# A change to a kernel

A Trainium2 kernel in Tile. Each change is traced through the code before it is run; then its result is given, and at the end why.

## The inputs

From the reference program:

~~~python
D_MODEL = 1024
BATCH = 1
SEQ = 512
DEPTH = 2
N_EVEN = (DEPTH + 1) // 2
N_ODD = DEPTH // 2
POOL_WINDOWS = (2, 4, 8, 16)
N_POOL_GROUPS = len(POOL_WINDOWS)
POOL_DIM = D_MODEL // 2
POOL_GROUP = POOL_DIM // N_POOL_GROUPS
HEAD_DIM = 64
N_HEADS = (D_MODEL // 2) // HEAD_DIM
N_KV_HEADS = 2
GQ = N_HEADS // N_KV_HEADS
Q_DIM = N_HEADS * HEAD_DIM
KV_DIM = N_KV_HEADS * HEAD_DIM
WINDOW = 128
BLOCK = 128
ROPE_THETA = 10000.0
MIX_IN_DIM = POOL_DIM + Q_DIM + 2 * KV_DIM
MIX_OUT_DIM = POOL_DIM + Q_DIM
MAX_POS_OFFSET = 1024
SSM_EXPAND = 2
SSM_D_INNER = SSM_EXPAND * D_MODEL
SSM_HEAD_DIM = 64
SSM_HEADS = SSM_D_INNER // SSM_HEAD_DIM
SSM_GROUPS = 8
SSM_STATE = 128
SSM_CONV = 4
SSM_CHUNK = 128
SSM_CONV_DIM = SSM_D_INNER + 2 * SSM_GROUPS * SSM_STATE
SSM_IN_DIM = SSM_D_INNER + SSM_CONV_DIM + SSM_HEADS
D_FF = 2816
FFN_CONV = 3
NORM_EPS = 1e-6
SSM_NORM_EPS = 1e-5
kernel_name = "hybrid_pool_swa_ssd_convffn"
~~~

The reference program's inputs, by name, type and shape:

~~~text
x: float32 [1, 512, 1024]
positions: int32 [1, 512]
norm_mix: float32 [2, 1024]
norm_ffn: float32 [2, 1024]
norm_final: float32 [1024]
mix_w_in: float32 [1, 1024, 1280]
pool_w: float32 [1, 4, 128, 128]
pool_scale: float32 [1, 512]
attn_sinks: float32 [1, 8]
mix_w_out: float32 [1, 1024, 1024]
ssm_w_in: float32 [1, 1024, 6176]
ssm_conv_w: float32 [1, 4, 4096]
ssm_conv_b: float32 [1, 4096]
ssm_dt_bias: float32 [1, 32]
ssm_A_log: float32 [1, 32]
ssm_D: float32 [1, 32]
ssm_norm: float32 [1, 2048]
ssm_w_out: float32 [1, 2048, 1024]
ffn_w_up: float32 [2, 1024, 5632]
ffn_conv_w: float32 [2, 3, 5632]
ffn_conv_b: float32 [2, 5632]
ffn_w_down: float32 [2, 2816, 1024]
~~~

## The kernel

This version passes the check below. Parts that the changes do not touch are left out, as marked.

~~~python
import math
from contextlib import ExitStack
import numpy as np
import concourse.bacc as bacc
import concourse.bass as bass
import concourse.tile as tile
from concourse import mybir
from concourse._compat import with_exitstack
from concourse.bass_utils import run_bass_kernel_spmd
F32 = mybir.dt.float32
F32R = mybir.dt.float32r
I32 = mybir.dt.int32
# ... lines 13 to 17 left out
P = 128
T = 512
NB = T // P
D = 1024
KD = D // P
# ... lines 23 to 26 left out
GROUPS = 8
POOL_WINDOWS = (2, 4, 8, 16)
EPS = 1e-6
SSM_EPS = 1e-5
C_NMIX = 0
C_NFFN = 16
C_NFIN = 32
C_PSC = 40
C_FW = 44
C_FB = C_FW + 2 * 3 * 44
C_SW = C_FB + 2 * 44
C_SB = C_SW + 4 * 32
C_SNW = C_SB + 32
C_SD = C_SNW + 16
NPAR = C_SD + 16
K_ID = 0
K_TRI = 128
K_ONE = 256
K_MASK = 384
K_INVF = 640
K_CNT = 641
# ... lines 48 to 54 stand in the diff
PI_C2 = 0.0019350051879882812
PI_C3 = 3.0199159795074593e-07
PI_LIM = 3.1415925
@with_exitstack
def trunk_kernel(ctx: ExitStack, tc: tile.TileContext, io):
    nc = tc.nc
    V, A, G, PE = nc.vector, nc.scalar, nc.gpsimd, nc.tensor
    cp = ctx.enter_context(tc.tile_pool(name="cp", bufs=1))
    wp = ctx.enter_context(tc.tile_pool(name="wp", bufs=2))
    sp = ctx.enter_context(tc.tile_pool(name="sp", bufs=2))
    tp = ctx.enter_context(tc.tile_pool(name="tp", bufs=2))
    pp = ctx.enter_context(tc.tile_pool(name="pp", bufs=2, space=PSUM))
    dp = ctx.enter_context(tc.tile_pool(name="dp", bufs=1, space=DRAM))
    uid = [0]
    def nm(s):
        uid[0] += 1
        return f"{s}{uid[0]}"
    def at(tag="A", dt=F32R):
        return sp.tile([P, T], dt, tag="A", name=nm("a"), bufs=16)
    def ct(dt=F32):
        return sp.tile([P, T], dt, tag="C", name=nm("c"), bufs=16)
    def bt(dt=F32R):
        return sp.tile([P, 4, T], dt, tag="B", name=nm("b"), bufs=4)
    def t2(tag, bufs, dt=F32):
        return tp.tile([P, T], dt, tag=tag, name=nm(tag), bufs=bufs)
    def mm():
        return pp.tile([P, T], F32, tag="mm", name=nm("mm"), bufs=4)
    def aux():
        return pp.tile([P, T], F32, tag="aux", name=nm("ax"), bufs=2)
    def yps2():
        return pp.tile([P, 2, T], F32, tag="yp", name=nm("yp"), bufs=1)
    x = cp.tile([P, KD, T], F32, name="x")
    par = cp.tile([P, NPAR], F32, name="par")
    con = cp.tile([P, NCON], F32, name="con")
    row = cp.tile([P, 72], F32, name="row")
    nc.sync.dma_start(par[:, :C_NFFN], io["par"][:, :C_NFFN])
    nc.sync.dma_start(x[:, 0, :], io["xT"][:, 0, :])
    idle = t2("sq", 2)
    V.memset(idle[:], 1.0)
    first = tp.tile([P, 1], F32, tag="first", name="first", bufs=1)
    V.memset(first[:], 1.0)
    A.activation(first[:], first[:], AF.Copy)
    ips = aux()
    for _ in range(WARMUP):
        PE.matmul(ips[:], lhsT=idle[:, P : 2 * P], rhs=idle[:], start=True, stop=True)
    ident = con[:, K_ID : K_ID + P]
    tri = con[:, K_TRI : K_TRI + P]
    swap = con[:, K_ROT : K_ROT + P]
    ones = con[:, K_ONE : K_ONE + P]
    def pc(c):
        return par[:, c : c + 1]
    def load_split(src, kt=8, cols=P):
        w = wp.tile([P, 8, P], F32, tag="w", name=nm("w"), bufs=3)
        h = wp.tile([P, 8, P], F32R, tag="wh", name=nm("wh"), bufs=3)
        l = wp.tile([P, 8, P], F32R, tag="wl", name=nm("wl"), bufs=3)
        nc.sync.dma_start(w[:, :kt, :cols], src)
        A.activation(h[:, :kt, :cols], w[:, :kt, :cols], AF.Copy)
        V.tensor_tensor(out=l[:, :kt, :cols], in0=w[:, :kt, :cols],
                        in1=h[:, :kt, :cols].bitcast(F32), op=ALU.subtract)
        return h, l
    def gemm(ps, ws, kt, rh, rl, first=True, last=True, ts=slice(0, T)):
        h, l = ws
        for k in range(kt):
# ... lines 118 to 123 stand in the diff
                               op0=ALU.mult, op1=ALU.subtract)
    class Stat:
        def __init__(self, count, width=T, lanes=(G,), late=0):
            self.n, self.w, self.lanes, self.late = 0, width, lanes, count - late
            self.parts = []
        def add(self, src):
            w = self.w
            lane = self.n % len(self.lanes)
            self.n += 1
            if len(self.parts) <= lane or self.n > self.late:
                sq = t2("X" if self.n > self.late + 1 else "sacc", 2)
                A.activation(sq[:, :w], src, AF.Square)
                self.parts.append(sq)
            else:
# ... lines 138 to 145 stand in the diff
                    PE.matmul(ps[:, c : c + 1], lhsT=part[:, c * P : (c + 1) * P], rhs=ones[:, 0:1],
                              start=i == 0, stop=i == len(self.parts) - 1)
            sm = tp.tile([P, 4, NB], F32, tag="rt", name=nm("rt"), bufs=2)
            v, s, r, q = (sm[:, i, :nb] for i in range(4))
            V.tensor_scalar(v, ps[:, 0:nb], 1.0 / dim, eps, op0=ALU.mult, op1=ALU.add)
            A.activation(s, v, AF.Sqrt)
            V.reciprocal(r, s)
# ... lines 153 to 167 stand in the diff
        def split(self, k):
            h, l = at(), at()
            split_scaled(x[:, k, :], pc(self.wcol0 + k), h[:], l[:])
            self.hs.append(h[:])
            self.ls.append(l[:])
        def square(self, k):
            self.stat.add(x[:, k, :])
        def tile(self, k):
            self.split(k)
            self.square(k)
    def add_residual(n, ps, rb=None):
        if rb is not None:
            t = t2("p", 3)
            V.tensor_tensor(out=t[:], in0=ps[:], in1=rb[:], op=ALU.mult)
            V.tensor_tensor(out=x[:, n, :], in0=x[:, n, :], in1=t[:], op=ALU.add)
        else:
            V.tensor_tensor(out=x[:, n, :], in0=ps[:], in1=x[:, n, :], op=ALU.add)
    def scaled(ps, rb, out):
        V.tensor_tensor(out=out, in0=ps, in1=rb[:], op=ALU.mult)
    def conv(src, dst, taps, b):
        A.activation(dst, src, AF.Identity, scale=pc(taps[-1]), bias=pc(b))
        for s in range(1, len(taps)):
            V.scalar_tensor_tensor(out=dst[:, s:], in0=src[:, : T - s], scalar=pc(taps[-1 - s]),
                                   in1=dst[:, s:], op0=ALU.mult, op1=ALU.add)
    def finish_out(down, nj, kh, kl):
        H = T // 2
        warm = tp.tile([P, 1], F32, tag="warm", name="warm", bufs=1)
        A.activation(warm[:], ones[:, 0:1], AF.Sqrt)
        ws = []
        for n in range(KD):
            w = wp.tile([P, 8, P], F32, tag="w", name=nm("w"), bufs=3)
            nc.sync.dma_start(w[:, :nj, :], down[n])
            hl = []
            for q in range(2):
                h, l = ((ct(F32R) if n >= KD // 2 else at()).rearrange("p (k m) -> p k m", k=4) for _ in range(2))
                wq = w[:, 4 * q : 4 * q + 4, :]
                A.activation(h, wq, AF.Copy)
                V.tensor_tensor(out=l, in0=wq, in1=h.bitcast(F32), op=ALU.subtract)
                hl.append((h, l))
            ws.append(hl)
        def run(ts):
            w = ts.stop - ts.start
            stat = Stat(KD, w, late=1)
            for n in range(KD):
                ps = mm()
                for q in range(2):
                    gemm(ps[:, :w], ws[n][q], 4, kh[4 * q :], kl[4 * q :], first=q == 0, last=q == 1, ts=ts)
                V.tensor_tensor(out=x[:, n, ts], in0=ps[:, :w], in1=x[:, n, ts], op=ALU.add)
                stat.add(x[:, n, ts])
            return stat
        body, rest = slice(0, H), slice(H, T)
        rb, _ = run(body).finish(D, EPS)
        stat = run(rest)
        for k in range(KD):
            V.scalar_tensor_tensor(out=x[:, k, body], in0=x[:, k, body], scalar=pc(C_NFIN + k),
                                   in1=rb[:, :H], op0=ALU.mult, op1=ALU.mult)
            nc.sync.dma_start(io["out"][k * P : (k + 1) * P, body], x[:, k, body])
        os = [tp.tile([P, 4, H], F32, tag="X", name=nm("o"), bufs=2) for _ in range(2)]
        for k in range(KD):
            A.activation(os[k // 4][:, k % 4, :], x[:, k, rest], AF.Copy, scale=pc(C_NFIN + k))
        pb, _ = stat.finish(D, EPS, copy=False)
        out = io["out"].rearrange("(k p) t -> p k t", p=P)
        for k in range(0, KD, 2):
            o = os[k // 4][:, k % 4 : k % 4 + 2, :]
            V.tensor_tensor(out=o, in0=o, in1=pb[:, :H].unsqueeze(1).to_broadcast([P, 2, H]), op=ALU.mult)
            nc.sync.dma_start(out[:, k : k + 2, rest], o)
    def ffn(layer, cur, nxt):
        rb, _ = cur.stat.finish(D, EPS)
        up, down = io["wup"], io["wdn"]
        for part, (j0, nj) in enumerate(FF_PARTS):
            kh, kl = [], []
            if part % 2 == 0 and layer == 0 or part % 2 == 1 and layer == 1:
                for j in range(nj):
                    kh.append(ct(F32R)[:])
                    kl.append(ct(F32R)[:])
            else:
                for q in range((nj + 3) // 4):
                    h4, l4 = bt(), bt()
                    for i in range(min(4, nj - 4 * q)):
                        kh.append(h4[:, i, :])
                        kl.append(l4[:, i, :])
            for jj in range(nj):
                j = j0 + jj
                cc = []
                for half in range(2):
                    f = half * NF + j
                    ws = load_split(up[layer, f])
                    ps = mm()
                    gemm(ps[:], ws, KD, cur.hs, cur.ls)
                    p = t2("p", 3)
                    scaled(ps[:], rb, p[:])
                    c = t2("acc", 3)
                    w0 = C_FW + layer * 132 + f
                    conv(p[:], c[:], (w0, w0 + 44, w0 + 88), C_FB + layer * 44 + f)
                    cc.append(c)
                u, g = cc
                A.activation(g[:], g[:], AF.Silu)
                V.tensor_tensor(out=u[:], in0=u[:], in1=g[:], op=ALU.mult)
                A.activation(kh[jj], u[:], AF.Copy)
                V.tensor_tensor(out=kl[jj], in0=u[:], in1=kh[jj].bitcast(F32), op=ALU.subtract)
            if part == len(FF_PARTS) - 1 and nxt is None:
                finish_out(down[layer, :, :, j0 : j0 + nj, :], nj, kh, kl)
                return
            for n in range(KD):
                ws = load_split(down[layer, n, :, j0 : j0 + nj, :], nj)
                ps = mm()
                gemm(ps[:], ws, nj, kh, kl)
# ... lines 275 to 281 stand in the diff
        phase, shift, sign = (con[:, K_PH + i : K_PH + i + 1] for i in range(3))
        V.tensor_copy(ang[:], pos[:])
        V.tensor_scalar(ang[:], ang[:], con[:, K_INVF : K_INVF + 1], 0.0, op0=ALU.mult, op1=ALU.add)
        V.tensor_scalar(n[:], ang[:], INV2PI, phase, op0=ALU.mult, op1=ALU.add)
        V.tensor_scalar(n[:], n[:], MAGIC, MAGIC, op0=ALU.add, op1=ALU.subtract)
        V.scalar_tensor_tensor(out=r[:], in0=n[:], scalar=-PI_C1, in1=ang[:], op0=ALU.mult, op1=ALU.add)
        V.scalar_tensor_tensor(out=r[:], in0=n[:], scalar=-PI_C2, in1=r[:], op0=ALU.mult, op1=ALU.add)
        V.scalar_tensor_tensor(out=r[:], in0=n[:], scalar=-PI_C3, in1=r[:], op0=ALU.mult, op1=ALU.add)
# ... lines 290 to 295 stand in the diff
            t = t2("L", 3)
            for head in range(2):
                nc.sync.dma_start(t[64 * head : 64 * head + 64, :], r[64 * half : 64 * half + 64, :])
            res.append(t)
        return res
# ... lines 301 to 331 stand in the diff
                G.tensor_copy(dst[:, :sh], src[:, :sh])
                G.tensor_tensor(out=dst[:, sh:], in0=src[:, sh:], in1=src[:, : T - sh], op=ALU.add)
# ... lines 334 to 381 stand in the diff
            V.tensor_tensor(out=es, in0=row[:, 64:72], in1=m, op=ALU.subtract)
            A.activation(es, es, AF.Exp)
            for i in range(8):
                si = sms[i][:, k0:]
                A.activation(si, si, AF.Exp, bias=neg[:, i : i + 1], accum_out=l[:, i : i + 1])
            V.tensor_tensor(out=l, in0=l, in1=es, op=ALU.add)
            V.reciprocal(r, l)
# ... lines 389 to 435 stand in the diff
        nc.sync.dma_start(wd[:], io["wdt"])
        wn = par[:, C_NMIX + 8 : C_NMIX + 16].unsqueeze(2).to_broadcast([P, KD, NH])
        V.tensor_tensor(out=wd[:], in0=wd[:], in1=wn, op=ALU.mult)
        dfm = mm()
        for k in range(KD):
            q = slice(k % 4 * NH, k % 4 * NH + NH)
            PE.matmul(dfm[q, :], lhsT=wd[:, k, :], rhs=x[:, k, :], start=k < 4, stop=k >= 4)
        dfs = t2("p", 3)
        A.activation(dfs[:], dfm[:], AF.Copy)
        dps = aux()
        for c in range(NB):
            PE.transpose(dps[:, c * P : (c + 1) * P], dfs[:, c * P : (c + 1) * P], ident)
        sd = cp.tile([P, 7, P], F32, name="sd")
        dt, av, acs, dec, dbc, e1, e2 = (sd[:, i, :] for i in range(7))
        def v3(a):
            return a.rearrange("p (c h) -> p c h", h=NH)
        V.reduce_sum(v3(dt), dps.rearrange("p (c q h) -> p c h q", c=NB, q=4), axis=AX.X)
        V.tensor_tensor(out=v3(dt), in0=v3(dt), in1=rt.unsqueeze(2).to_broadcast([P, NB, NH]), op=ALU.mult)
        V.tensor_tensor(out=v3(dt), in0=v3(dt), in1=row[:, 0:NH].unsqueeze(1).to_broadcast([P, NB, NH]),
                        op=ALU.add)
        A.activation(e1, dt, AF.Abs)
        A.activation(e1, e1, AF.Exp, scale=-1.0)
        V.tensor_scalar(e2, e1, 2.0, 0.0, op0=ALU.add, op1=ALU.add)
        V.reciprocal(e2, e2)
        V.tensor_tensor(out=e1, in0=e1, in1=e2, op=ALU.mult)
        V.tensor_tensor(out=e2, in0=e1, in1=e1, op=ALU.mult)
        V.tensor_scalar(av, e2, 1.0 / 17.0, 0.0, op0=ALU.mult, op1=ALU.add)
        for d in (15.0, 13.0, 11.0, 9.0, 7.0, 5.0, 3.0):
            V.scalar_tensor_tensor(out=av, in0=av, scalar=1.0 / d, in1=e2, op0=ALU.add, op1=ALU.mult)
        V.scalar_tensor_tensor(out=av, in0=av, scalar=1.0, in1=e1, op0=ALU.add, op1=ALU.mult)
        V.tensor_scalar(e1, dt, 0.0, 0.0, op0=ALU.max, op1=ALU.add)
        V.scalar_tensor_tensor(out=dt, in0=av, scalar=2.0, in1=e1, op0=ALU.mult, op1=ALU.add)
        ea = tp.tile([P, NH], F32, tag="ea", name="ea", bufs=1)
        A.activation(ea[:], row[:, NH : 2 * NH], AF.Exp)
        V.scalar_tensor_tensor(out=v3(av), in0=v3(dt), scalar=-1.0,
                               in1=ea[:].unsqueeze(1).to_broadcast([P, NB, NH]), op0=ALU.mult, op1=ALU.mult)
        ps = aux()
        PE.matmul(ps[:, 0:P], lhsT=tri, rhs=av, start=True, stop=True)
        PE.matmul(ps[:, P : 2 * P], lhsT=ones, rhs=av, start=True, stop=True)
        PE.matmul(ps[:, 2 * P : 3 * P], lhsT=av, rhs=tri, start=True, stop=True)
        V.tensor_copy(acs, ps[:, 0:P])
        V.tensor_tensor(out=dec, in0=ps[:, P : 2 * P], in1=acs, op=ALU.subtract)
        A.activation(dec, dec, AF.Exp)
        A.activation(dbc, ps[:, P : 2 * P], AF.Exp)
# ... lines 480 to 482 left out
        stat = Stat(16)
        y4 = [bt(F32) for _ in range(4)]
        yv = [y4[i // 4][:, i % 4, :] for i in range(16)]
        def project(t):
            ws = load_split(io["wsi"][t])
            ps = mm()
            gemm(ps[:], ws, KD, cur.hs, cur.ls)
            return ps
        def project_conv(t, dst):
            ps = project(t)
            p = t2("p", 3)
            scaled(ps[:], rb, p[:])
            c = t - 16
            conv(p[:], dst, tuple(C_SW + 32 * i + c for i in range(4)), C_SB + c)
            A.activation(dst, dst, AF.Silu)
        for g in range(GROUPS):
            zs, xs = [], []
            for i in range(2):
                ps = project(2 * g + i)
                z = ct()
                scaled(ps[:], rb, z[:])
                A.activation(z[:], z[:], AF.Silu)
# ... lines 505 to 512 left out
            pb = aux()
# ... lines 514 to 517 left out
            X = tp.tile([P, NB, 4, 64], F32, tag="X", name=nm("X"), bufs=2)
            XD = tp.tile([P, 3, 4, 64], F32, tag="XD", name=nm("XD"), bufs=1)
            dt4, dec4 = (v3(a)[:, :, 4 * g : 4 * g + 4].unsqueeze(3) for a in (dt, dec))
            for t in range(2):
# ... lines 522 to 524 left out
                hs = slice(2 * t, 2 * t + 2)
                V.tensor_tensor(out=X[:, :, hs, :], in0=px.rearrange("p (c h d) -> p c h d", c=NB, h=2),
                                in1=dt4[:, :, hs, :].to_broadcast([P, NB, 2, 64]), op=ALU.mult)
            G.tensor_tensor(out=XD[:], in0=X[:, 0:3], in1=dec4[:, 0:3].to_broadcast([P, 3, 4, 64]),
                            op=ALU.mult)
            pcb = aux()
            for c in range(NB):
                cs = slice(c * P, (c + 1) * P)
                PE.matmul(pcb[:, cs], lhsT=Bt[:, cs], rhs=Ct[:, cs], start=True, stop=True)
            cb = ct()
            V.tensor_tensor(out=cb.rearrange("p (c l) -> p c l", c=NB),
                            in0=pcb.rearrange("p (c l) -> p c l", c=NB),
                            in1=tri.unsqueeze(1).to_broadcast([P, NB, P]), op=ALU.mult)
            Y2 = yps2()
            Y = [Y2[:, t, :] for t in range(2)]
            prev = None
            for c in range(NB):
                cs = slice(c * P, (c + 1) * P)
                h0 = c * NH + 4 * g
                R = tp.tile([P, 4, P], F32, tag="R", name=nm("R"), bufs=3)
                nc.sync.dma_start(R[:], scr[h0 : h0 + 4, :].partition_broadcast(P))
                L = tp.tile([P, 4, P], F32, tag="L", name=nm("L"), bufs=3)
                for r in range(4):
                    V.tensor_scalar(L[:, r, :], R[:, r, :], acs[:, h0 + r : h0 + r + 1], 0.0,
                                    op0=ALU.subtract, op1=ALU.min)
                A.activation(L[:], L[:], AF.Exp)
                V.tensor_tensor(out=L[:], in0=L[:], in1=cb[:, cs].unsqueeze(1).to_broadcast([P, 4, P]),
                                op=ALU.mult)
                if c:
                    A.activation(R[:], R[:], AF.Exp)
                    G.tensor_tensor(out=R[:], in0=R[:], in1=Ct[:, cs].unsqueeze(1).to_broadcast([P, 4, P]),
                                    op=ALU.mult)
                yr = [Y2[(r % 2) * 64 : (r % 2) * 64 + 64, r // 2, cs] for r in range(4)]
                for r in range(4):
                    PE.matmul(yr[r], lhsT=X[:, c, r, :], rhs=L[:, r, :], start=True, stop=c == 0)
                if c:
                    for r in range(4):
                        PE.matmul(yr[r], lhsT=prev[:, r, :], rhs=R[:, r, :], start=False, stop=True)
                if c < NB - 1:
                    pst = aux()[:, :256].rearrange("p (r d) -> p r d", r=4)
                    PE.matmul(pst, lhsT=Bk[:, cs], rhs=XD[:, c], start=True, stop=True)
                    new = tp.tile([P, 4, 64], F32, tag="S", name=nm("S"), bufs=3)
                    if c == 0:
                        V.tensor_copy(new[:], pst)
                    else:
                        for r in range(4):
                            V.scalar_tensor_tensor(out=new[:, r, :], in0=prev[:, r, :],
                                                   scalar=dbc[:, h0 + r : h0 + r + 1], in1=pst[:, r, :],
                                                   op0=ALU.mult, op1=ALU.add)
                    prev = new
            for t in range(2):
                f = 2 * g + t
                V.scalar_tensor_tensor(out=yv[f], in0=xs[t][:], scalar=pc(C_SD + f), in1=Y[t],
                                       op0=ALU.mult, op1=ALU.add)
                V.tensor_tensor(out=yv[f], in0=yv[f], in1=zs[t][:], op=ALU.mult)
                stat.add(yv[f])
        kh, kl = [], []
        for f in range(16):
            h, l = (at(), at()) if f < 8 else (ct(F32R), ct(F32R))
            split_scaled(yv[f], pc(C_SNW + f), h[:], l[:])
            kh.append(h[:])
            kl.append(l[:])
        rb2 = None
        for n in range(KD):
            ps = mm()
            for half in range(2):
                ws = load_split(io["wso"][n, :, 8 * half : 8 * half + 8, :])
                gemm(ps[:], ws, 8, kh[8 * half :], kl[8 * half :], first=half == 0, last=half == 1)
            if rb2 is None:
                rb2, _ = stat.finish(2 * D, SSM_EPS)
# ... lines 595 to 631 stand in the diff
def _constants():
    c = np.zeros((P, NCON), np.float32)
    i = np.arange(P)
    c[:, K_ID : K_ID + P] = np.eye(P)
    c[:, K_TRI : K_TRI + P] = i[:, None] <= i[None, :]
    c[:, K_ROT : K_ROT + P] = np.eye(P)[i ^ 32]
    c[:, K_PH] = np.where(i < 64, 0.25, 0.0)
    c[:, K_PH + 1] = np.where(i < 64, 0.5 * math.pi, 0.0)
    c[:, K_PH + 2] = np.where((i >= 64) & (i % 64 < 32), -1.0, 1.0)
    c[:, K_ONE : K_ONE + P] = 1.0
    rel = i[:, None] + P - np.arange(2 * P)[None, :]
    c[:, K_MASK : K_MASK + 256] = np.where((rel >= 0) & (rel < P), 0.0, -1e30)
    inv = (10000.0 ** (-np.arange(0, 64, 2) / 64.0)).astype(np.float32)
    c[:, K_INVF] = inv[i % 32]
    t = np.arange(16)
    for g, w in enumerate(POOL_WINDOWS):
        c[:, K_CNT + 16 * g : K_CNT + 16 * (g + 1)] = w / np.minimum(t + 1, w)
    return c
def _tiled(w):
    k, n = w.shape
    return np.ascontiguousarray(w.reshape(k // P, P, n // P, P).transpose(2, 1, 0, 3))
def _cols(v):
    return v.reshape(-1, P).T
def _layout(i):
    i = {k: np.asarray(v) for k, v in i.items()}
    a = {}
    a["xT"] = np.ascontiguousarray(i["x"][0].T.reshape(KD, P, T).transpose(1, 0, 2))
    a["pos"] = np.ascontiguousarray(i["positions"].reshape(1, T))
# ... lines 660 to 662 left out
    a["wmi"] = _tiled(i["mix_w_in"][0][:, cols])
    wmo = _tiled(i["mix_w_out"][0][np.concatenate([np.arange(512), 512 + qcols])])
    a["wmo"] = np.ascontiguousarray(wmo.reshape(4, 2, P, 2, 4, P).transpose(3, 0, 2, 1, 4, 5).reshape(2, 4, P, 8, P))
    a["poolw"] = np.ascontiguousarray(i["pool_w"][0].transpose(1, 0, 2))
    wsi = i["ssm_w_in"][0]
    a["wsi"] = _tiled(wsi[:, : 6144])
    a["wdt"] = np.ascontiguousarray(wsi[:, 6144:].reshape(KD, P, NH).transpose(1, 0, 2))
# ... lines 670 to 672 left out
    par = [_cols(i["norm_mix"]), _cols(i["norm_ffn"]), _cols(i["norm_final"]), _cols(i["pool_scale"]),
           _cols(i["ffn_conv_w"]), _cols(i["ffn_conv_b"]), _cols(i["ssm_conv_w"]), _cols(i["ssm_conv_b"]),
           _cols(i["ssm_norm"]), _cols(np.repeat(i["ssm_D"].reshape(-1), 64))]
    a["par"] = np.ascontiguousarray(np.concatenate(par, axis=1))
    a["row"] = np.concatenate([i["ssm_dt_bias"].reshape(-1), i["ssm_A_log"].reshape(-1),
                               i["attn_sinks"].reshape(-1)]).reshape(1, 72)
    a["con"] = _constants()
    return a
def kernel(**inputs):
    arrays = _layout(inputs)
    nc = bacc.Bacc("TRN2", target_bir_lowering=False, num_devices=1)
    io = {k: nc.dram_tensor(k, v.shape, mybir.dt.from_np(v.dtype), kind="ExternalInput").ap()
          for k, v in arrays.items()}
    io["out"] = nc.dram_tensor("out", (D, T), F32, kind="ExternalOutput").ap()
    with tile.TileContext(nc, schedule_with_timeline_sim=True) as tc:
        trunk_kernel(tc, io)
    r = run_bass_kernel_spmd(nc, [arrays], core_ids=[0])
    return np.ascontiguousarray(r.results[0]["out"].T)[None]
~~~

## The check

Each version is built for the chip and then run in the instruction-level simulator with its race detector on. The run must end, and the outputs must be finite and agree with the reference within bounds. A version can fail by a data race, a semaphore race, a deadlock, NaN or inf, wrong values, a read of memory that it has not written, or a refusal by the build. The simulator fills memory that was never written with NaN and refuses most reads of bytes that still belong to an earlier tile. Tile gives a tile its slot at its first write; tiles of one tag take their slots in the order in which the code first writes them, while other ready work may be reordered; a deadlock over slots is found when the kernel is built.

## Change 1, to the kernel above

~~~diff
--- before.py
+++ after.py
@@ -48,7 +48,12 @@
 K_PH = K_CNT + 64
 K_ROT = K_PH + 3
 NCON = K_ROT + P
+PE_ENGINE = mybir.EngineType.PE
 WARMUP = 3
+HURRY = 3000
+SCORES_AT = ((56, 62), (66, 70), (75, 79), (88, 92))
+ATTEND_AT = ((84,), (95, 98), (102, 105), (108, 111))
+POOL_AT = (89, 85, 81, 76)
 INV2PI = 1.0 / (2.0 * math.pi)
 MAGIC = 12582912.0
 PI_C1 = 6.28125
@@ -118,6 +123,39 @@
             PE.matmul(ps, lhsT=h[:, k, :], rhs=rh[k][:, ts], start=first and k == 0, stop=False)
             PE.matmul(ps, lhsT=h[:, k, :], rhs=rl[k][:, ts], start=False, stop=False)
             PE.matmul(ps, lhsT=l[:, k, :], rhs=rh[k][:, ts], start=False, stop=last and k == kt - 1)
+    class Line:
+        def __init__(self, start=0):
+            self.n, self.steps, self.sides = start, [], []
+        def product(self, ws, kt, hs, ls, done, part=lambda w: w):
+            got = {}
+            def step(k):
+                if k == 0:
+                    got["ps"], got["ws"] = mm(), [part(w) for w in ws()]
+                gemm(got["ps"][:], [w[:, k : k + 1, :] for w in got["ws"]], 1, hs[k:], ls[k:],
+                     first=k == 0, last=k == kt - 1)
+                if k == kt - 1:
+                    done(got["ps"])
+            self.steps += [(lambda k=k: step(k)) for k in range(kt)]
+        def at(self, pos, fn):
+            self.sides.append((pos, len(self.sides), fn))
+        def run(self):
+            todo = sorted(self.sides, key=lambda s: s[:2])
+            for i, step in enumerate(self.steps):
+                while todo and todo[0][0] <= self.n + i:
+                    todo.pop(0)[2]()
+                step()
+            for _, _, fn in todo:
+                fn()
+    def ahead(loads):
+        ready = []
+        def more():
+            if loads:
+                ready.append(loads.pop(0)())
+        more()
+        def take():
+            more()
+            return ready.pop(0)
+        return take
     def split_scaled(src, wcol, h, l):
         A.activation(h, src, AF.Copy, scale=wcol)
         V.scalar_tensor_tensor(out=l, in0=src, scalar=wcol, in1=h.bitcast(F32),
@@ -138,8 +176,8 @@
                 sq, acc = t2("sq", 2), self.parts[lane]
                 A.activation(sq[:, :w], src, AF.Square)
                 self.lanes[lane].tensor_tensor(out=acc[:, :w], in0=acc[:, :w], in1=sq[:, :w], op=ALU.add)
-        def finish(self, dim, eps, copy=True):
-            w, nb = self.w, self.w // P
+        def sums(self, dim, eps):
+            nb = self.w // P
             ps = aux()
             for c in range(nb):
                 for i, part in enumerate(self.parts):
@@ -153,15 +191,21 @@
             V.scalar_tensor_tensor(out=q, in0=r, scalar=-0.5, in1=r, op0=ALU.mult, op1=ALU.mult)
             V.tensor_tensor(out=q, in0=q, in1=v, op=ALU.mult)
             V.scalar_tensor_tensor(out=r, in0=q, scalar=1.5, in1=r, op0=ALU.add, op1=ALU.mult)
+            return r
+        def spread(self, r, copy=True):
+            w, nb = self.w, self.w // P
             pb = aux()
             for c in range(nb):
                 PE.matmul(pb[:, c * P : (c + 1) * P], lhsT=r[:, c : c + 1].to_broadcast([P, P]), rhs=ident,
                           start=True, stop=True)
             if not copy:
-                return pb, r
+                return pb
             rb = t2("rb", 1)
             A.activation(rb[:, :w], pb[:, :w], AF.Copy)
-            return rb, r
+            return rb
+        def finish(self, dim, eps, copy=True):
+            r = self.sums(dim, eps)
+            return self.spread(r, copy), r
     class Next:
         def __init__(self, wcol0, lanes=(G,)):
             self.wcol0, self.stat, self.hs, self.ls = wcol0, Stat(KD, lanes=lanes), [], []
@@ -275,7 +319,7 @@
                 add_residual(n, ps)
                 if part == len(FF_PARTS) - 1:
                     nxt.tile(n)
-    def rope_tables(rb):
+    def rope_angles():
         pos = t2("p", 3, I32)
         nc.sync.dma_start(pos[:], io["pos"].partition_broadcast(P))
         ang, n, r = t2("acc", 3), t2("p", 3), t2("L", 3)
@@ -290,6 +334,8 @@
         V.tensor_scalar(r[:], r[:], shift, PI_LIM, op0=ALU.add, op1=ALU.min)
         V.tensor_scalar(r[:], r[:], -PI_LIM, 0.0, op0=ALU.max, op1=ALU.add)
         A.activation(r[:], r[:], AF.Sin, scale=sign)
+        return r
+    def rope_tables(r, rb):
         V.tensor_tensor(out=r[:], in0=r[:], in1=rb[:], op=ALU.mult)
         res = []
         for half in range(2):
@@ -301,31 +347,51 @@
     def mixer(cur, nxt, first_ps):
         poolw = tp.tile([P, 4, P], F32, tag="R", name="poolw", bufs=3)
         nc.sync.dma_start(poolw[:], io["poolw"])
-        rb, rt = cur.stat.finish(D, EPS)
         hp, lp, ha, la = bt(), bt(), bt(), bt()
-        def project(t):
-            if t < len(first_ps):
-                return first_ps[t]
-            ps = mm()
-            gemm(ps[:], load_split(io["wmi"][t]), KD, cur.hs, cur.ls)
-            return ps
-        def unrotated(t):
-            ps = project(t)
+        line = Line(2 * KD)
+        take = ahead([lambda t=t: load_split(io["wmi"][t]) for t in (2, 3, 4, 5, 9, 8, 7, 6)]
+                     + [lambda h=h, n=n: load_split(io["wmo"][h, n]) for h in range(2) for n in range(4)])
+        scale, tables, ub, po = {}, [], {}, {}
+        def unrotated(ps):
             f, s = ct(), ct()
             A.activation(f[:], ps[:], AF.Copy)
             for b in range(4):
                 G.dma_start(s[32 * b : 32 * b + 32, :], f[32 * (b ^ 1) : 32 * (b ^ 1) + 32, :])
             return f, s
         def rotate(f, s):
+            cos, sin = tables
             G.tensor_tensor(out=f[:], in0=f[:], in1=cos[:], op=ALU.mult)
             V.tensor_tensor(out=s[:], in0=s[:], in1=sin[:], op=ALU.mult)
             V.tensor_tensor(out=f[:], in0=f[:], in1=s[:], op=ALU.add)
-            return f
-        def pool(g, w):
-            ps = project(6 + g)
-            ub = ct()
-            scaled(ps[:], rb, ub[:])
-            src = ub
+        raw = [unrotated(first_ps[0])]
+        vf = t2("p", 3)
+        vt = tp.tile([P, 3, 4, 64], F32, tag="XD", name="vt", bufs=1).rearrange("p a b c -> p (a b c)")
+        A.activation(vf[:], first_ps[1][:], AF.Copy)
+        angles = rope_angles()
+        def sums():
+            scale["rt"] = cur.stat.sums(D, EPS)
+        def spread():
+            scale["rb"] = cur.stat.spread(scale["rt"])
+            tables.extend(rope_tables(angles, scale["rb"]))
+            rotate(*raw[0])
+        def values():
+            pv = aux()
+            for c in range(NB):
+                PE.transpose(pv[:, c * P : (c + 1) * P], vf[:, c * P : (c + 1) * P], ident)
+            for c in range(NB):
+                A.activation(vt[:, c * P : (c + 1) * P], pv[:, c * P : (c + 1) * P], AF.Copy,
+                             scale=scale["rt"][:, c : c + 1])
+        def query(ps):
+            raw.append(unrotated(ps))
+            if tables:
+                rotate(*raw[-1])
+            else:
+                late.append(raw[-1])
+        late = []
+        def pooled(g, ps):
+            ub[g] = t2("R", 3) if g >= 2 else ct()
+            scaled(ps[:], scale["rb"], ub[g][:])
+            src = ub[g]
             for m in range(g + 1):
                 sh = 1 << m
                 dst = t2("acc", 3)
@@ -334,48 +400,38 @@
                 src = dst
             V.tensor_tensor(out=src[:, :16], in0=src[:, :16],
                             in1=con[:, K_CNT + 16 * g : K_CNT + 16 * (g + 1)], op=ALU.mult)
-            V.scalar_tensor_tensor(out=ub[:], in0=src[:], scalar=1.0 / w, in1=ub[:],
+            V.scalar_tensor_tensor(out=ub[g][:], in0=src[:], scalar=1.0 / POOL_WINDOWS[g], in1=ub[g][:],
                                    op0=ALU.mult, op1=ALU.subtract)
-            po = aux()
-            PE.matmul(po[:], lhsT=poolw[:, g, :], rhs=ub[:], start=True, stop=True)
-            split_scaled(po[:], pc(C_PSC + g), hp[:, g, :], lp[:, g, :])
-        raw = [unrotated(0)]
-        ps = project(1)
-        vf, vt = t2("p", 3), ct()
-        A.activation(vf[:], ps[:], AF.Copy)
-        raw += [unrotated(t) for t in range(2, 6)]
-        cos, sin = rope_tables(rb)
-        k, *q = [rotate(*r) for r in raw]
-        for g in range(2):
-            pool(g, POOL_WINDOWS[g])
-        pv = aux()
-        for c in range(NB):
-            PE.transpose(pv[:, c * P : (c + 1) * P], vf[:, c * P : (c + 1) * P], ident)
-        for c in range(NB):
-            A.activation(vt[:, c * P : (c + 1) * P], pv[:, c * P : (c + 1) * P], AF.Copy, scale=rt[:, c : c + 1])
+        def pool_map(g):
+            ps = aux()
+            PE.matmul(ps[:], lhsT=poolw[:, g, :], rhs=ub[g][:], start=True, stop=True)
+            split_scaled(ps[:], pc(C_PSC + g), hp[:, g, :], lp[:, g, :])
         mask = con[:, K_MASK : K_MASK + 256]
-        def scores(n):
+        blocks = []
+        def scores(n, jj):
+            if jj == 0:
+                blocks.append(({}, tp.tile([P, 5, 8], F32, tag="st", name=nm("st"), bufs=3)))
+            sms, st = blocks[n]
             k0 = 0 if n else P
             keys = slice(n * P + k0 - P, (n + 1) * P)
-            sms = {}
-            st = tp.tile([P, 5, 8], F32, tag="st", name=nm("st"), bufs=3)
-            for jj in range(2):
-                ss = [mm().rearrange("p (j k) -> p j k", j=2) for _ in range(2)]
+            ss = yps2().rearrange("p s (j k) -> p s j k", j=2)
+            for j in range(2):
+                for p in range(2):
+                    rows = slice(64 * p, 64 * p + 64)
+                    PE.matmul(ss[:, p, j, k0:], lhsT=raw[1 + 2 * jj + j][0][rows, n * P : (n + 1) * P],
+                              rhs=raw[0][0][rows, keys], start=True, stop=True)
+            for p in range(2):
+                sm = (t2("p", 3) if n == 2 and jj else ct()).rearrange("p (j k) -> p j k", j=2)
                 for j in range(2):
-                    for p in range(2):
-                        rows = slice(64 * p, 64 * p + 64)
-                        PE.matmul(ss[p][:, j, k0:], lhsT=q[2 * jj + j][rows, n * P : (n + 1) * P],
-                                  rhs=k[rows, keys], start=True, stop=True)
-                for p in range(2):
-                    sm = ct().rearrange("p (j k) -> p j k", j=2)
-                    for j in range(2):
-                        i = 4 * p + 2 * jj + j
-                        V.tensor_tensor_reduce(out=sm[:, j, k0:], in0=ss[p][:, j, k0:], in1=mask[:, k0:],
-                                               scale=0.125, scalar=row[:, 64 + i : 65 + i], op0=ALU.add,
-                                               op1=ALU.max, accum_out=st[:, 0, i : i + 1])
-                        sms[i] = sm[:, j, :]
-            return sms, st
-        def soften(n, sms, st):
+                    i = 4 * p + 2 * jj + j
+                    V.tensor_tensor_reduce(out=sm[:, j, k0:], in0=ss[:, p, j, k0:], in1=mask[:, k0:],
+                                           scale=0.125, scalar=row[:, 64 + i : 65 + i], op0=ALU.add,
+                                           op1=ALU.max, accum_out=st[:, 0, i : i + 1])
+                    sms[i] = sm[:, j, :]
+            if jj:
+                soften(n)
+        def soften(n):
+            sms, st = blocks[n]
             k0 = 0 if n else P
             m, neg, l, es, r = (st[:, i, :] for i in range(5))
             V.tensor_scalar(neg, m, -1.0, 0.0, op0=ALU.mult, op1=ALU.add)
@@ -389,47 +445,73 @@
             for i in range(8):
                 si = sms[i][:, k0:]
                 G.tensor_scalar(si, si, r[:, i : i + 1], 0.0, op0=ALU.mult, op1=ALU.add)
-        def attend(n, sms):
-            k0 = 0 if n else P
+        def turn(n, i):
+            c0 = (0 if n else P) + i * P
+            pt = yps2()
+            for h in range(8):
+                PE.transpose(pt[:, h // 4, (h % 4) * P : (h % 4 + 1) * P], blocks[n][0][h][:, c0 : c0 + P], ident)
+            pT = tp.tile([P, 2, T], F32, tag="X", name=nm("pT"), bufs=2)
+            with tc.high_priority(offset=HURRY):
+                A.activation(pT[:], pt[:], AF.Copy)
+            po[n, i] = pT
+        def weigh(n, i):
             kbs = ([n - 1] if n else []) + [n]
-            o = aux()
-            for i, kb in enumerate(kbs):
-                c0 = k0 + i * P
-                pt = yps2()
-                for h in range(8):
-                    PE.transpose(pt[:, h // 4, (h % 4) * P : (h % 4 + 1) * P], sms[h][:, c0 : c0 + P], ident)
-                pT = tp.tile([P, 2, T], F32, tag="X", name=nm("pT"), bufs=2)
-                A.activation(pT[:], pt[:], AF.Copy)
-                for p in range(2):
-                    PE.matmul(o[p * 64 : p * 64 + 64, :], lhsT=vt[:, kb * P + p * 64 : kb * P + p * 64 + 64],
-                              rhs=pT[:, p, :], start=i == 0, stop=i == len(kbs) - 1)
+            if i == 0:
+                po[n] = aux()
+            o, kb = po[n], kbs[i]
+            for p in range(2):
+                PE.matmul(o[p * 64 : p * 64 + 64, :], lhsT=vt[:, kb * P + p * 64 : kb * P + p * 64 + 64],
+                          rhs=po[n, i][:, p, :], start=i == 0, stop=i == len(kbs) - 1)
+            if i < len(kbs) - 1:
+                return
             o4 = o.rearrange("p (j t) -> p j t", j=4)
             hh, ll = ha[:, :, n * P : (n + 1) * P], la[:, :, n * P : (n + 1) * P]
-            A.activation(hh, o4, AF.Copy)
-            V.tensor_tensor(out=ll, in0=o4, in1=hh.bitcast(F32), op=ALU.subtract)
-        def out_half(half, n2, h, l):
-            ws = load_split(io["wmo"][half, n2])
-            for i in range(2):
-                ps = mm()
-                gemm(ps[:], [w[:, 4 * i : 4 * i + 4, :] for w in ws], 4,
-                     [h[:, j, :] for j in range(4)], [l[:, j, :] for j in range(4)])
-                add_residual(2 * n2 + i, ps)
-                if half:
-                    nxt.tile(2 * n2 + i)
-        blocks = [scores(0)]
-        for n in range(NB):
-            if n + 1 < NB:
-                blocks.append(scores(n + 1))
-            soften(n, *blocks[n])
-            if n:
-                attend(n - 1, blocks[n - 1][0])
-        attend(NB - 1, blocks[NB - 1][0])
-        for g in range(2, 4):
-            pool(g, POOL_WINDOWS[g])
-        for n2 in range(4):
-            out_half(0, n2, hp, lp)
-        for n2 in range(4):
-            out_half(1, n2, ha, la)
+            with tc.high_priority(offset=HURRY):
+                A.activation(hh, o4, AF.Copy)
+                V.tensor_tensor(out=ll, in0=o4, in1=hh.bitcast(F32), op=ALU.subtract)
+        for j in range(4):
+            line.product(take, KD, cur.hs, cur.ls, query)
+        for g in range(3, -1, -1):
+            line.product(take, KD, cur.hs, cur.ls, lambda ps, g=g: pooled(g, ps))
+        pair, first = {}, {}
+        def out_ws(half, n):
+            if n % 2 == 0:
+                pair[half] = take()
+            return [w[:, n % 2 * 4 : n % 2 * 4 + 4, :] for w in pair[half]]
+        def first_step(j, n):
+            if j == 3:
+                first[n] = mm(), out_ws(0, n)
+            ps, ws = first[n]
+            gemm(ps[:], [w[:, j : j + 1, :] for w in ws], 1, [hp[:, j, :]], [lp[:, j, :]], first=j == 3, last=j == 0)
+            if j == 0:
+                add_residual(n, ps)
+        line.steps += [(lambda j=j, n=n: first_step(j, n)) for j in range(3, -1, -1) for n in range(4)]
+        for n in range(4, KD):
+            line.product(lambda n=n: out_ws(0, n), 4, [hp[:, j, :] for j in range(4)],
+                         [lp[:, j, :] for j in range(4)], lambda ps, n=n: add_residual(n, ps))
+        def last(n, ps):
+            add_residual(n, ps)
+            nxt.tile(n)
+        for n in range(KD):
+            line.product(lambda n=n: out_ws(1, n), 4, [ha[:, j, :] for j in range(4)],
+                         [la[:, j, :] for j in range(4)], lambda ps, n=n: last(n, ps))
+        def rotate_late():
+            for r in late:
+                rotate(*r)
+        line.at(22, sums)
+        line.at(34, values)
+        line.at(36, spread)
+        line.at(36, rotate_late)
+        for n, places in enumerate(SCORES_AT):
+            for jj, pos in enumerate(places):
+                line.at(pos, lambda n=n, jj=jj: scores(n, jj))
+        for g, pos in enumerate(POOL_AT):
+            line.at(pos, lambda g=g: pool_map(g))
+        for n, places in enumerate(ATTEND_AT):
+            for i, pos in enumerate(places):
+                line.at(pos, lambda n=n, i=i: turn(n, i))
+                line.at(pos + 3, lambda n=n, i=i: weigh(n, i))
+        line.run()
     def ssm(cur, nxt):
         rb, rt = cur.stat.finish(D, EPS)
         wd = wp.tile([P, KD, NH], F32, tag="w", name="wd", bufs=3)
@@ -595,37 +677,38 @@
             add_residual(n, ps, rb2)
             nxt.tile(n)
     st = [Next(C_NMIX), Next(C_NFFN), Next(C_NMIX + 8), Next(C_NFFN + 8)]
-    raw, halves, first_ps = [], [], [mm(), mm()]
-    for t in range(2):
-        raw.append(wp.tile([P, 8, P], F32, tag="w", name=nm("w"), bufs=3))
-        halves.append([wp.tile([P, 8, P], F32R, tag=tag, name=nm(tag), bufs=3) for tag in ("wh", "wl")])
-    for k in range(KD):
-        if k:
-            nc.sync.dma_start(x[:, k, :], io["xT"][:, k, :])
-        if k in (0, 1, 3, 4):
-            i = (0, 1, 3, 4).index(k)
-            t, ks = i % 2, slice(4 * (i // 2), 4 * (i // 2) + 4)
-            nc.sync.dma_start(raw[t][:, ks, :], io["wmi"][t][:, ks, :])
-    for k in range(KD):
-        if k % 4 == 0:
-            ks = slice(k, k + 4)
+    with tc.manual_schedule(engines={PE_ENGINE}):
+        raw, halves, first_ps = [], [], [mm(), mm()]
+        for t in range(2):
+            raw.append(wp.tile([P, 8, P], F32, tag="w", name=nm("w"), bufs=3))
+            halves.append([wp.tile([P, 8, P], F32R, tag=tag, name=nm(tag), bufs=3) for tag in ("wh", "wl")])
+        for k in range(KD):
+            if k:
+                nc.sync.dma_start(x[:, k, :], io["xT"][:, k, :])
+            if k in (0, 1, 3, 4):
+                i = (0, 1, 3, 4).index(k)
+                t, ks = i % 2, slice(4 * (i // 2), 4 * (i // 2) + 4)
+                nc.sync.dma_start(raw[t][:, ks, :], io["wmi"][t][:, ks, :])
+        for k in range(KD):
+            if k % 4 == 0:
+                ks = slice(k, k + 4)
+                for t in range(2):
+                    (h, l), w = halves[t], raw[t]
+                    if t:
+                        A.activation(h[:, ks, :], w[:, ks, :], AF.Copy)
+                    else:
+                        V.tensor_copy(h[:, ks, :], w[:, ks, :])
+                    V.tensor_tensor(out=l[:, ks, :], in0=w[:, ks, :], in1=h[:, ks, :].bitcast(F32), op=ALU.subtract)
+            st[0].split(k)
             for t in range(2):
-                (h, l), w = halves[t], raw[t]
-                if t:
-                    A.activation(h[:, ks, :], w[:, ks, :], AF.Copy)
-                else:
-                    V.tensor_copy(h[:, ks, :], w[:, ks, :])
-                V.tensor_tensor(out=l[:, ks, :], in0=w[:, ks, :], in1=h[:, ks, :].bitcast(F32), op=ALU.subtract)
-        st[0].split(k)
-        for t in range(2):
-            gemm(first_ps[t][:], [w[:, k : k + 1, :] for w in halves[t]], 1, st[0].hs[k:], st[0].ls[k:],
-                 first=k == 0, last=k == KD - 1)
-    for k in range(KD):
-        st[0].square(k)
-    nc.sync.dma_start(con[:], io["con"])
-    nc.sync.dma_start(par[:, C_NFFN:], io["par"][:, C_NFFN:])
-    nc.sync.dma_start(row[:], io["row"].partition_broadcast(P))
-    mixer(st[0], st[1], first_ps)
+                gemm(first_ps[t][:], [w[:, k : k + 1, :] for w in halves[t]], 1, st[0].hs[k:], st[0].ls[k:],
+                     first=k == 0, last=k == KD - 1)
+        for k in range(KD):
+            st[0].square(k)
+        nc.sync.dma_start(con[:], io["con"])
+        nc.sync.dma_start(par[:, C_NFFN:], io["par"][:, C_NFFN:])
+        nc.sync.dma_start(row[:], io["row"].partition_broadcast(P))
+        mixer(st[0], st[1], first_ps)
     ffn(0, st[1], st[2])
     ssm(st[2], st[3])
     ffn(1, st[3], None)
~~~

### Trace

**1. Hunks in order.**
- Constants: PE_ENGINE, HURRY, SCORES_AT, ATTEND_AT and POOL_AT are added.
- `Line` and `ahead` are added. `Line` numbers steps and runs side functions before the step at their position. `ahead` keeps one weight load in front.
- `Stat.finish` is split into `sums` and `spread` (tags aux, rt, rb).
- `rope_tables` is split: `rope_angles` builds r in tag L and `rope_tables` scales it.
- `mixer` becomes a `Line(2 * KD)`. `vt` moves to tag XD, pool inputs 2 and 3 to tag R, scores to tag yp, and two score tiles of block 2 to tag p.
- `turn` and `weigh` replace `attend`. Half 0 of the output runs four products interleaved over four mm banks.
- The main part places the first products and `mixer` under `tc.manual_schedule(engines={PE_ENGINE})`.

**2. Position map.** `self.n` stays 16. Four query products of 8 steps take 16..47. Pool products g = 3, 2, 1, 0 take 48..55, 56..63, 64..71 and 72..79. The 16 `first_step` calls take 80..95: j=3 at 80..83, j=2 at 84..87, j=1 at 88..91, j=0 at 92..95. Half 0 for n=4..7 takes 96..111. Half 1 takes 112..143. A side at position p is emitted just before step p.

**3. `sums` and `spread`: are the values made before use?** `sums` at 22 sets `scale["rt"]`, and `values` at 34 reads it. `spread` at 36 sets `rb` and `tables`. Queries finishing at 23 and 31 find `tables` empty and go to `late`. `rotate_late` at 36 has a later insertion index than `spread`, so it runs after it. Queries at 39 and 47 rotate at once. `late = []` is bound before any query runs. The first pool read of `rb` is at 55. Order holds.

**4. Weights.** `take` gives 2, 3, 4, 5, 9, 8, 7, 6, then eight wmo loads. Half 0 takes at n=0, 2, 4, 6 and half 1 likewise, so 16 loads match 16 takes. At 82 two pairs are live and one load is ahead, which fits the three buffers of tags w, wh and wl.

**5. Pool maps against `first_step`.** hp[:, 3] is written by the map at 76 and read at 80. hp[:, 2] is written at 81 and read at 84; hp[:, 1] at 85, read at 88; hp[:, 0] at 89, read at 92. Every write precedes its read in code. Tag R holds poolw, ub[3] and ub[2], which is three of three.

**6. mm banks around step 80.** There are four buffers. The g=0 product takes one at 72, and its reader is `scaled(ps[:], scale["rb"], ub[g][:])` in `pooled(0)`, emitted at step 79. Then `if j == 3: first[n] = mm(), out_ws(0, n)` takes one bank each at 80, 81, 82 and 83. Each of those is held until its `add_residual` at 92..95. So step 83 needs the bank of the g=0 product, and that bank is free only after `scaled` into ub[0] has run. Can that op run before step 83?

**7. Tag C, 16 slots, when ub[0] is first written.** Allocations in code order:
- Five f and five s tiles come from `unrotated`. The s tiles are free after `rotate`. Each f is the key or a query. The key raw[0][0] is read by `scores` up to 92, raw[1] and raw[2] up to 88, raw[3] and raw[4] up to 92. Five slots stay held.
- Scores at 56, 62, 66, 70 and 75 take two `ct()` each, which is ten slots. Scores at 79 is n=2, jj=1 and uses `t2("p", 3)`.
- ub[1] at 71 takes one slot.

The total is 5 + 10 + 1 = 16. ub[0], being `ct()` since g=0, is the seventeenth.

**8. Which of the 16 can be released before step 83?** Block 0's four are last read by `turn(0, 0)` at 84. Block 1's are read at 95 and 98, and block 2's two at 102 and 105. ub[1] is last read by `pool_map(1)` at 85. The f tiles are read at 88 and 92. Every release waits for a PE instruction at 84 or later.

The loop is therefore: step 83 waits for the mm bank of g=0; that bank waits for `scaled` into ub[0]; ub[0] waits for a C slot; the earliest C slot waits for the transposes at 84; those stand behind step 83 on PE. The mixer's PE instructions lie inside `manual_schedule(engines={PE_ENGINE})`, taken by its name to keep PE in code order. The Trainium skill's TensorE page says only LDWEIGHTS is pulled ahead and matmuls keep program order, so the hardware queue does not open the loop. `high_priority` covers only A and V work of `turn` and `weigh`, none of it before 84.

**9. Could another engine free a slot?** `soften` works in place on sms and releases nothing. Tiles of tag C are first written in code order, so later score tiles at 88 cannot matter. Nothing breaks the loop.

**10. Tags X and yp.** pT of (1,0) is read by `weigh` at 98, inserted ahead of `turn(1, 1)` at 98. At most two pT are live, so X is enough. Each yp tile is drained by V or A before the next one needs the bank. No further loop there.

**11. ha and la against half 1.** `weigh(3, 1)` is at 111 + 3 = 114 and writes ha[:, :, 384:512] and la likewise. Half 1, n=0 reads `rh[k][:, ts]` with ts = 0..512 at 112 and 113, for j=0 and 1. These reads stand in code before the only write of those columns. hp, lp, ha and la are the first four tiles of tag B, so those bytes have never been written. This is a second fault, a read of unwritten SBUF, met only if a program gets built and run.

**12. Weighing.** Two independent faults stand. The slot loop around step 83 holds for any order of the other engines while PE keeps code order, and loops over slots are found at build time. The read of ha at 112 would show only in the simulator. The forecast is a deadlock found by the build; if PE order were not kept, the unwritten read would be the expected failure.

Verdict before the run: it deadlocks (chance of passing: 3 in 100).

### Result

The version deadlocked.

~~~text
DeadlockException: Deadlock detected!
Tile wh159_920 (needed by I-923, InstActivation from kernel.py::116) is waiting for a slot of tag 'wh' of pool 'wp' (bufs=3); all of that tag's slots are held by wh120_683, wh134_769, wh140_787.
Tile c130_760 (needed by I-761, InstTensorTensor from kernel.py::230) is waiting for a slot of tag 'C' of pool 'sp' (bufs=16); all of that tag's slots are held by c110_615, c111_618, c113_638, c114_641, c115_671, c124_703, c125_706, c42_234, c55_302, c61_340, c72_410, c78_451, c91_514, c92_517, c98_550, c99_553.
Tile mm142_795 (needed by I-796, InstMatmult from kernel.py::123) is waiting for a slot of tag 'mm' of pool 'pp' (bufs=4); all of that tag's slots are held by mm118_681, mm132_767, mm137_781, mm138_785.
Tile w192_1110 (needed by I-1113, InstDMACopy from kernel.py::115) is waiting for a slot of tag 'w' of pool 'wp' (bufs=3); all of that tag's slots are held by w158_919, w168_982, w181_1059.
If the tiles on a line above must be live at the same time, raise bufs= for their tag or give some of them another tag.
  line 770, in kernel: with tile.TileContext(nc, schedule_with_timeline_sim=True) as tc:
~~~

## Trying a fix

Steps 6 to 8 found it: c130_760 is ub[0], mm118_681 the g=0 bank and mm142_795 the bank for step 83. Tag R can serve ub[0] once pool_map(3) at 76 frees ub[3]. Step 11's early read of ha and la is mended too.

~~~diff
--- before.py
+++ after.py
@@ -53,5 +53,5 @@
 HURRY = 3000
 SCORES_AT = ((56, 62), (66, 70), (75, 79), (88, 92))
-ATTEND_AT = ((84,), (95, 98), (102, 105), (108, 111))
+ATTEND_AT = ((84,), (95, 98), (102, 105), (106, 109))
 POOL_AT = (89, 85, 81, 76)
 INV2PI = 1.0 / (2.0 * math.pi)
@@ -390,5 +390,5 @@
         late = []
         def pooled(g, ps):
-            ub[g] = t2("R", 3) if g >= 2 else ct()
+            ub[g] = ct() if g == 1 else t2("R", 3)
             scaled(ps[:], scale["rb"], ub[g][:])
             src = ub[g]
~~~

ub[0] waits only for PE work at 76, so the g=0 bank drains before step 83. The four C tiles of scores at 88 and 92 find block 0's four slots and ub[1]'s, free from 84 and 85. weigh(3, 1) moves to 112, ahead of that step; at most two pT stay live. No tag grows. The residual risk is a fault in left-out lines, or one that the build error hid. Chance of passing: 82 in 100.

The patched version passed the check.

The check passed, so the two edits together free ub[0]'s wait and put `weigh(3, 1)` before step 112; neither was tested alone, and the patched version was not run on a chip. It cures the fault. It gives up spacing: `turn(3, 0)` now follows `turn(2, 1)` by one position, and ub[0] waits for `pool_map(3)`. Moving `turn(0, 0)` from 84 to 82 is another place, untried.

## Why change 1 failed

A slot wait is harmless only if its release can happen without the waiting work. Here the release stood behind a matmul that itself waited, on an engine held to code order. That `tc.manual_schedule(engines={PE_ENGINE})` holds that order is read from its name and fits the message. `ct()` for g=0 also stood in the passing kernel, but there `pool(g, POOL_WINDOWS[g])` for g=0 and 1 came before the scores, and no manual PE block existed.

For the second fault, a read must stand in code after the write of its bytes; before the change, `attend(NB - 1, blocks[NB - 1][0])` preceded each `out_half(1, n2, ha, la)`.

A deadlock found while building gives no program, so no chip is harmed.

The trace in hindsight. The forecast was right, by the real cause. Steps 6 to 8 decided it, and their counts recount.

Step 8's reading of `manual_schedule` "by its name" was a guess; the results fit it but do not prove it. The queue rule it cites from the TensorE page concerns execution, not this build loop.

Step 11's second fault recounts: `weigh(3, 1)` at 111 + 3 = 114 against reads at 112 and 113. No run met it, since the build stopped first.

To carry over. When a change fixes one engine's order or lets more tiles of a tag live at once, count that tag's live tiles at each first write it affects, then check that the instruction releasing the next slot does not stand behind one that waits for that slot, directly or through the slots of other tags.
